# A change to a kernel

A Trainium2 kernel in raw Bass. Each change is traced through the code before it is run; then its result is given, and at the end why.

## The inputs

From the reference program:

~~~python
D_MODEL = 1024
BATCH = 1
SEQ = 2048
DEPTH = 1
DEC_BATCH = 1
DEC_SEQ = 32
PAST_LEN = 1024
CHUNK = 64
MIX_WIDTH = D_MODEL
MLSTM_WIDTH = MIX_WIDTH // 2
MLSTM_HEADS = 4
QK_DIM = MLSTM_WIDTH // MLSTM_HEADS
V_DIM = MLSTM_WIDTH // MLSTM_HEADS
ATT_WIDTH = MIX_WIDTH - MLSTM_WIDTH
ATT_HEADS = 8
ATT_HEAD_DIM = ATT_WIDTH // ATT_HEADS
KV_HEADS = 2
GQA_GROUP = ATT_HEADS // KV_HEADS
WINDOW = 128
WINDOW_CHUNKS = WINDOW // CHUNK
D_FF = 4 * D_MODEL
PLE_DIM = 256
EPS = 1e-6
PROJ_SIZES = (MLSTM_WIDTH, MLSTM_WIDTH, MLSTM_WIDTH, MLSTM_WIDTH, MLSTM_HEADS, MLSTM_HEADS,
              ATT_WIDTH, KV_HEADS * ATT_HEAD_DIM, KV_HEADS * ATT_HEAD_DIM)
PROJ_WIDTH = sum(PROJ_SIZES)
kernel_name = "hymba_mlstm_swa_sink_alibi_stream_step"
_drawn_inputs = setup_inputs
def setup_inputs(seed: int = 0) -> dict:
    key = jax.random.key(seed)
    ks = jax.random.split(key, 24)
    nrm = lambda k, shape, scale: jax.random.normal(k, shape, jnp.float32) * scale
    w_keep = min(WINDOW, PAST_LEN)
    return {
        "x_prompt": nrm(ks[0], (BATCH, SEQ, D_MODEL), 1.0),
        "x_sample": nrm(ks[1], (DEC_BATCH, DEC_SEQ, D_MODEL), 1.0),
        "cache_swa_k": nrm(ks[2], (DEPTH, DEC_BATCH, w_keep, KV_HEADS, ATT_HEAD_DIM), 1.0),
        "cache_swa_v": nrm(ks[3], (DEPTH, DEC_BATCH, w_keep, KV_HEADS, ATT_HEAD_DIM), 1.0),
        "state_mlstm_c": nrm(ks[4], (DEPTH, DEC_BATCH, MLSTM_HEADS, QK_DIM, V_DIM), 0.1),
        "state_mlstm_n": nrm(ks[5], (DEPTH, DEC_BATCH, MLSTM_HEADS, QK_DIM), 0.1),
        "state_mlstm_m": nrm(ks[6], (DEPTH, DEC_BATCH, MLSTM_HEADS), 1.0),
        "p_prompt": nrm(ks[7], (DEPTH, BATCH, SEQ, PLE_DIM), 1.0),
        "p_sample": nrm(ks[8], (DEPTH, DEC_BATCH, DEC_SEQ, PLE_DIM), 1.0),
        "g_mix": 1.0 + nrm(ks[9], (DEPTH, D_MODEL), 0.02),
        "w_in": nrm(ks[10], (DEPTH, D_MODEL, PROJ_WIDTH), D_MODEL ** -0.5),
        "b_igate": nrm(ks[11], (DEPTH, MLSTM_HEADS), 0.1),
        "b_fgate": 3.0 + nrm(ks[12], (DEPTH, MLSTM_HEADS), 0.1),
        "g_head": 1.0 + nrm(ks[13], (DEPTH, MLSTM_WIDTH), 0.02),
        "attn_sinks": nrm(ks[14], (DEPTH, ATT_HEADS), 0.5),
        "w_out": nrm(ks[15], (DEPTH, MIX_WIDTH, D_MODEL), MIX_WIDTH ** -0.5),
        "g_mlp": 1.0 + nrm(ks[16], (DEPTH, D_MODEL), 0.02),
        "w_up": nrm(ks[17], (DEPTH, D_MODEL, D_FF), D_MODEL ** -0.5),
        "w_down": nrm(ks[18], (DEPTH, D_FF, D_MODEL), D_FF ** -0.5),
        "g_ple": 1.0 + nrm(ks[19], (DEPTH, D_MODEL), 0.02),
        "w_ple_gate": nrm(ks[20], (DEPTH, D_MODEL, D_MODEL), D_MODEL ** -0.5),
        "w_ple_proj": nrm(ks[21], (DEPTH, PLE_DIM, D_MODEL), PLE_DIM ** -0.5),
        "g_final": 1.0 + nrm(ks[22], (D_MODEL,), 0.02),
    }
def setup_inputs(seed=0):
    import zlib
    import numpy as np
    out = dict(_drawn_inputs(seed))
    spreads = {}
    factors = {'g_head': 7.795, 'attn_sinks': 8.0, 'g_mlp': 3.424, 'g_ple': 8.0, 'g_final': 2.821}
    for name, (base, spread) in spreads.items():
        noise = np.random.default_rng([zlib.crc32(name.encode()), seed]).standard_normal(out[name].shape)
        drawn = base * np.exp(spread * noise) if base else spread * noise
        out[name] = __import__('jax').numpy.asarray(drawn.astype(out[name].dtype))
    for name, factor in factors.items():
        out[name] = (out[name] * factor).astype(out[name].dtype)
    return out
~~~

## The kernel

This version passes the check below. Parts that the changes do not touch are left out, as marked.

~~~python
from contextlib import ExitStack
from typing import NamedTuple
import concourse.bass as bass
from concourse import mybir
F32 = mybir.dt.float32
F32R = mybir.dt.float32r
ALU = mybir.AluOpType
ACT = mybir.ActivationFunctionType
AX = mybir.AxisListType
P = 128
D = 1024
KC = D // P
SEQ, DEC = 2048, 32
NT = SEQ // P
TOK = SEQ + DEC
HEADS, QK = 4, 128
# ... lines 17 to 19 left out
Q_COL = GATE_COL + 2 * HEADS
AH, KVH, HD = 8, 2, 64
GRP = AH // KVH
# ... lines 23 to 25 left out
FF = 4 * D
PLE = 256
EPS = 1e-6
MASKED = -1e30
MLP_BLOCK = 256
NB = 512
# ... lines 32 to 35 left out
def tile_at(i, slot):
    return Tile(i, slot, DEC if isinstance(i, int) and i == NT else P)
def reached(eng, sem, count):
    if isinstance(count, int) and count <= 0:
        return
    eng.wait_ge(sem, count)
def all_of(eng, sem, i, per=1):
    reached(eng, sem, (i + 1) * per)
def slot_loaded(eng, sems, t):
    reached(eng, sems[t.slot], t.i * 8 + 16 - 8 * t.slot)
def rounds(eng, body, last):
    for r in range(3):
        body(r, r % 2)
    with eng.Fori(0, (NT - 6) // 2) as turn:
        body(turn * 2 + 3, 1)
        body(turn * 2 + 4, 0)
    for r in range(NT - 3, last + 1):
        body(r, r % 2)
def exists(i):
    return not isinstance(i, int) or 0 <= i <= NT
def split_product(eng, out, lhs, rhs, chunks, first=True, last=True):
    (lh, ll), (rh, rl) = lhs, rhs
    for k in chunks:
        f, e = first and k == chunks[0], last and k == chunks[-1]
        eng.matmul(out, lh(k), rh(k), start=f, stop=False)
        eng.matmul(out, lh(k), rl(k), start=False, stop=False)
        ins = eng.matmul(out, ll(k), rh(k), start=False, stop=e)
    return ins
def token_rows(eng, i, n):
    return slice(i * P, i * P + n) if isinstance(i, int) else bass.ds(eng.snap(i * P), n)
def norm_rows(dve, sem, rooted, i, x, gain, out, stats, ms):
    base = i * NORM
    groups = 2 * D // NB
    for c in range(D // NB):
        ins = dve.bn_stats(stats[:, c, :], x[:, c * NB:(c + 1) * NB])
    ins.then_inc(sem, 1)
    by_group = stats.rearrange("p c (g s) -> p (c g) s", s=3)
    mean, spread = by_group[:, :, 1], by_group[:, :, 2]
    dve.wait_ge(sem, base + 1)
    dve.tensor_tensor(ms[:, 0:groups], mean, mean, ALU.mult).then_inc(sem, 1)
    dve.wait_ge(sem, base + 2)
    dve.scalar_tensor_tensor(ms[:, 0:groups], ms[:, 0:groups], float(D // groups), spread, ALU.mult, ALU.add).then_inc(sem, 1)
    dve.wait_ge(sem, base + 3)
    dve.reduce_sum(ms[:, 4:5], ms[:, 0:groups], AX.X).then_inc(sem, 1)
    dve.wait_ge(sem, base + 4)
    dve.tensor_scalar(ms[:, 5:6], ms[:, 4:5], 1.0 / D, EPS, ALU.mult, ALU.add).then_inc(sem, 1)
    all_of(dve, rooted, i)
    dve.scalar_tensor_tensor(out, x, ms[:, 6:7], gain, ALU.mult, ALU.mult).then_inc(sem, 1)
# ... lines 84 to 89 stand in the diff
    pool.wait_ge(made, 1)
    pool.affine_select(out=ident, in_=ident, compare_op=ALU.not_equal, fill=1.0, base=0,
                       pattern=[[-1, P]], channel_multiplier=1).then_inc(made, 1)
def mlstm_phase(nc, x_prompt, x_sample, g_mix, w_in, b_igate, b_fgate, g_head, state_c, state_n, state_m,
                mixed, out_c, out_n, out_m):
    MC = Q_COL
    PIECES = 4
    PC = MC // PIECES
    with ExitStack() as ctx:
        def sb(name, shape, dt=F32):
            return ctx.enter_context(nc.sbuf_tensor("m_" + name, shape, dt))
        def ps(name, shape):
            return ctx.enter_context(nc.psum_tensor("m_" + name, shape, F32))
        def sem(name):
            return ctx.enter_context(nc.semaphore("m_" + name))
        w_hi, w_lo = sb("w_hi", [P, KC, MC], F32R), sb("w_lo", [P, KC, MC], F32R)
        w_raw = sb("w_raw", [P, 2, PC])
        x = sb("x", [P, 2, D])
        hT_hi, hT_lo = sb("hT_hi", [P, 2, KC, P], F32R), sb("hT_lo", [P, 2, KC, P], F32R)
        gmix = sb("gmix", [P, D])
        q, k = sb("q", [P, 2, MW]), sb("k", [P, 2, MW])
# ... lines 111 to 117 left out
        ident = sb("ident", [P, P])
# ... lines 119 to 125 left out
        cols = sb("cols", [P, 16])
        stats, ms = sb("stats", [P, 2, 6]), sb("ms", [P, 8])
        minus_half = sb("minus_half", [P, HEADS])
# ... lines 129 to 139 left out
        ident_made, consts_in, const_sb, dec_in = sem("ident_made"), sem("consts_in"), sem("const_sb"), sem("dec_in")
        w_in_sem, w_hi_made, w_lo_made = [sem("w_raw0"), sem("w_raw1")], sem("w_hi_made"), sem("w_lo_made")
        x_in, normed, h_turned = [sem("x_in0"), sem("x_in1")], sem("normed"), sem("h_turned")
        h_hi, h_lo, rooted, heads_rooted = sem("h_hi"), sem("h_lo"), sem("rooted"), sem("heads_rooted")
        gates_ps, gates_sb, rows_ps, row_step, row_act = (sem(n) for n in ("gates_ps", "gates_sb", "rows_ps", "row_step", "row_act"))
        q_ps, k_ps, v_ps, o_ps = (sem(n) for n in ("q_ps", "k_ps", "v_ps", "o_ps"))
        q_sb, k_sb, v_sb, o_sb = (sem(n) for n in ("q_sb", "k_sb", "v_sb", "o_sb"))
        cols_ps, cols_sb, masked, decayed = (sem(n) for n in ("cols_ps", "cols_sb", "masked", "decayed"))
        qk_turned, qT_sb, kT_sb, q_scaled, k_scaled = (sem(n) for n in ("qk_turned", "qT_sb", "kT_sb", "q_scaled", "k_scaled"))
        qs_turned, qsT_sb, scores_ps, state_ps = (sem(n) for n in ("qs_turned", "qsT_sb", "scores_ps", "state_ps"))
        weighted, C_made, C_moved, num_ps, squared, fin_step, out_done, state_out = (
            sem(n) for n in ("weighted", "C_made", "C_moved", "num_ps", "squared", "fin_step", "out_done", "state_out"))
# ... lines 152 to 155 left out
        def _(sp):
            sp.dma_start(x[:, 0, :], x_prompt[0:P, :]).then_inc(x_in[0], 16)
            sp.dma_start(x[:, 1, :], x_prompt[P:2 * P, :]).then_inc(x_in[1], 16)
            sp.dma_start(gmix[:], g_mix.partition_broadcast(P)).then_inc(consts_in, 16)
            sp.dma_start(gbias[:, 0:1], b_igate.rearrange("(h a) -> h a", a=1)).then_inc(consts_in, 16)
            sp.dma_start(gbias[:, 1:2], b_fgate.rearrange("(h a) -> h a", a=1)).then_inc(consts_in, 16)
            sp.dma_start(ghead[:], g_head.partition_broadcast(P)).then_inc(consts_in, 16)
# ... lines 163 to 165 left out
            for n in range(PIECES * KC):
                c, col, raw = n // PIECES, n % PIECES * PC, n % 2
                reached(sp, w_lo_made, n - 1)
                sp.dma_start(w_raw[:, raw, :], w_in[c * P:(c + 1) * P, col:col + PC]).then_inc(w_in_sem[raw], 16)
            def body(r, slot):
                j = r - 1
                if exists(r + 2):
                    nxt = tile_at(r + 2, slot)
                    src = x_sample if nxt.n < P else x_prompt[token_rows(sp, nxt.i, P), :]
                    all_of(sp, h_turned, r)
                    sp.dma_start(x[0:nxt.n, nxt.slot, :], src).then_inc(x_in[nxt.slot], 16)
                if exists(j):
                    t = tile_at(j, 1 - slot)
                    dst = mixed[token_rows(sp, j, t.n), :]
                    all_of(sp, fin_step, j, FIN_STEPS)
                    sp.dma_start(dst, heads_out[0:t.n, :]).then_inc(out_done, 16)
                if isinstance(j, int) and j >= NT - 1:
                    which = j - (NT - 1)
                    all_of(sp, C_made, j)
                    all_of(sp, row_step, j, ROW_STEPS)
                    n = tile_at(j, 0).n
                    sp.dma_start(out_c[which].rearrange("h d v -> d h v"), C_new[:, :, 0:QK]).then_inc(state_out, 16)
                    sp.dma_start(out_n[which].rearrange("h d -> d h"), C_new[:, :, QK], allow_slow_non_contiguous=True).then_inc(state_out, 16)
                    sp.dma_start(out_m[which].rearrange("(h a) -> h a", a=1), m_rows[:, j % 2, n - 1:n]).then_inc(state_out, 16)
            rounds(sp, body, NT + 1)
            sp.wait_ge(out_done, 16 * (NT + 1))
            sp.wait_ge(state_out, 16 * 6)
        @block.gpsimd
        def _(pool):
# ... lines 195 to 199 left out
            pool.memset(minus_half[:], -0.5).then_inc(ident_made, 1)
            pool.wait_ge(ident_made, 5)
            def root(t):
                norm_root(pool, normed, rooted, t.i, ms[0:t.n], minus_half[0:t.n, 0:1])
            root(tile_at(0, 0))
            root(tile_at(1, 1))
            def body(r, slot):
                if exists(r + 2):
                    root(tile_at(r + 2, slot))
                if exists(r - 1):
                    m = tile_at(r - 1, 1 - slot).n
                    reached(pool, fin_step, (r - 1) * FIN_STEPS + 6)
                    pool.tensor_tensor(fin[0:m, 3, :], fin[0:m, 6, :], minus_half[0:m, :], ALU.pow).then_inc(heads_rooted, 1)
            rounds(pool, body, NT + 1)
        @block.scalar
        def _(act):
            def split_h(t):
                all_of(act, h_turned, t.i)
                all_of(act, o_ps, t.i - 2)
                act.activation(hT_hi[:, t.slot, :, 0:t.n], turned[:, :, 0:t.n], ACT.Copy).then_inc(h_hi, 1)
            split_h(tile_at(0, 0))
            for n in range(PIECES * KC):
                c, col, raw = n // PIECES, n % PIECES * PC, n % 2
                act.wait_ge(w_in_sem[raw], 16 * (n // 2 + 1))
                act.activation(w_hi[:, c, col:col + PC], w_raw[:, raw, :], ACT.Copy).then_inc(w_hi_made, 1)
# ... lines 225 to 370 left out
        def _(dve):
            def norm(t):
                slot_loaded(dve, x_in, t)
                xt = x[0:t.n, t.slot, :]
                norm_rows(dve, normed, rooted, t.i, xt, gmix[0:t.n, :], xt, stats[0:t.n], ms[0:t.n])
# ... lines 376 to 390 left out
            for n in range(PIECES * KC):
                c, col, raw = n // PIECES, n % PIECES * PC, n % 2
# ... lines 393 to 488 left out
def attention_phase(nc, x_prompt, x_sample, g_mix, w_in, sinks, w_out, cache_k, cache_v, mixed, x_mid,
                    out_k, out_v):
    QKV = AW + 2 * KVW
    PREV, CUR = 0, 1
    SCALE = HD ** -0.5
    with ExitStack() as ctx:
        def sb(name, shape, dt=F32):
            return ctx.enter_context(nc.sbuf_tensor("a_" + name, shape, dt))
        def ps(name, shape):
            return ctx.enter_context(nc.psum_tensor("a_" + name, shape, F32))
        def sem(name):
            return ctx.enter_context(nc.semaphore("a_" + name))
        def sems(names):
            return [sem(n) for n in names.split()]
        wa_hi, wa_lo = sb("wa_hi", [P, KC, QKV], F32R), sb("wa_lo", [P, KC, QKV], F32R)
        wo_hi, wo_lo = sb("wo_hi", [P, KC, D], F32R), sb("wo_lo", [P, KC, D], F32R)
        w_raw = sb("w_raw", [P, 2, D])
        x, x_sum = sb("x", [P, 2, D]), sb("x_sum", [P, 2, D])
        gmix = sb("gmix", [P, D])
        hT_hi, hT_lo = sb("hT_hi", [P, 2, KC, P], F32R), sb("hT_lo", [P, 2, KC, P], F32R)
# ... lines 509 to 522 left out
        ident = sb("ident", [P, P])
        stats, ms, minus_half = sb("stats", [P, 2, 6]), sb("ms", [P, 8]), sb("minus_half", [P, 1])
# ... lines 525 to 528 left out
        made, consts_in, const_sb, cache_turned, cache_out, last_out = sems("made consts_in const_sb cache_turned cache_out last_out")
        w_in_sem, (w_hi_made, w_lo_made) = sems("w_raw0 w_raw1"), sems("w_hi_made w_lo_made")
        x_in, heads_loaded, x_sum_in = sems("x_in0 x_in1"), sems("heads_in0 heads_in1"), sems("x_sum_in0 x_sum_in1")
        normed, rooted, h_turned, h_hi, h_lo = sems("normed rooted h_turned h_hi h_lo")
# ... lines 533 to 537 left out
        W_PIECES = 2 * KC
# ... lines 539 to 546 left out
        def _(sp):
# ... lines 548 to 553 left out
            for n in range(W_PIECES):
                c, raw = n % KC, n % 2
# ... lines 556 to 594 left out
            def root(t):
                norm_root(pool, normed, rooted, t.i, ms[0:t.n], minus_half[0:t.n])
            root(tile_at(0, 0))
            root(tile_at(1, 1))
            def body(r, slot):
                if exists(r + 2):
                    root(tile_at(r + 2, slot))
# ... lines 602 to 654 left out
        def _(pe):
            pe.wait_ge(made, 2)
            def turn(t, src, done):
                for c in range(KC):
                    ins = pe.transpose(turned[:, c, 0:t.n], src(c), ident[0:t.n, 0:t.n])
                ins.then_inc(done, 1)
# ... lines 661 to 667 left out
            def project_out(half, chunks):
                cols = slice(half * NB, (half + 1) * NB)
# ... lines 670 to 698 left out
            first, second = range(KC // 2), range(KC // 2, KC)
# ... lines 700 to 771 left out
        def _(dve):
            def norm(t):
                slot_loaded(dve, x_in, t)
                xt = x[0:t.n, t.slot, :]
                norm_rows(dve, normed, rooted, t.i, xt, gmix[0:t.n, :], xt, stats[0:t.n], ms[0:t.n])
            def split(i, hi_made, lo, hi, n, lo_made):
                all_of(dve, hi_made, i)
                dve.tensor_tensor(lo, turned[:, :, 0:n], hi, ALU.subtract).then_inc(lo_made, 1)
# ... lines 780 to 797 left out
            def divide(t, g):
# ... lines 799 to 807 left out
                dst = att[0:n, t.slot, g * GRP * HD:(g + 1) * GRP * HD].rearrange("p (h d) -> p h d", h=GRP)
                dve.tensor_tensor(dst, out_ps[g][0:n, 0:GRP * HD].rearrange("p (h d) -> p h d", h=GRP),
                                  f(DEN).unsqueeze(2).to_broadcast([n, GRP, HD]), ALU.mult).then_inc(averaged, 1)
            def add(t, half):
                cols = slice(half * NB, (half + 1) * NB)
# ... lines 813 to 830 left out
            for n in range(W_PIECES):
                c, raw = n % KC, n % 2
                hi, lo, width = (wa_hi, wa_lo, QKV) if n < KC else (wo_hi, wo_lo, D)
# ... lines 834 to 866 left out
def mlp_phase(nc, x_mid, g_mlp, w_up, w_down, x_mlp):
    BLOCKS = FF // MLP_BLOCK
    FC = MLP_BLOCK // P
    HALF = NT // 2
    GT = 4
    GW = GT * P
    TOKENS = HALF * P + DEC
    with ExitStack() as ctx:
        def sb(name, shape, dt=F32):
            return ctx.enter_context(nc.sbuf_tensor("f_" + name, shape, dt))
        def ps(name, shape):
            return ctx.enter_context(nc.psum_tensor("f_" + name, shape, F32))
        def sems(names):
            return [ctx.enter_context(nc.semaphore("f_" + n)) for n in names.split()]
        acc = sb("acc", [P, HALF + 1, D])
        h_even = sb("h", [P, D])
        hT_hi, hT_lo = sb("hT_hi", [P, KC, TOKENS], F32R), sb("hT_lo", [P, KC, TOKENS], F32R)
# ... lines 884 to 886 left out
        raw = sb("raw", [P, 2, D])
# ... lines 888 to 891 left out
        ident = sb("ident", [P, P])
        stats, ms, minus_half = sb("stats", [P, 2, 6]), sb("ms", [P, 8]), sb("minus_half", [P, 1])
        up_ps = [ps("up0", [P, FC, GW]), ps("up1", [P, FC, GW])]
        down_ps = [ps("down0", [P, D]), ps("down1", [P, D])]
        raw_in, (w_hi_made, w_lo_made) = sems("raw_in0 raw_in1"), sems("w_hi_made w_lo_made")
        made, gain_in, acc_out, cleared = sems("made gain_in acc_out cleared")
        acc_in = sems(" ".join(f"acc_in{n}" for n in range(HALF + 1)))
        normed, rooted, h_turned, h_hi, h_lo = sems("normed rooted h_turned h_hi h_lo")
        up_done, rectified, squared, u_hi, u_lo, down_done, added = sems("up_done rectified squared u_hi u_lo down_done added")
        PIECES = 8
# ... lines 902 to 915 left out
        def blocks(eng, half, body):
            first, last = half * BLOCKS, (half + 1) * BLOCKS - 1
# ... lines 918 to 924 left out
        def _(sp):
            def load_weights(first_col, b):
                up = w_up[:, first_col].rearrange("(n c p) f -> n p c f", n=2, p=P)
                down = w_down[first_col, :].rearrange("(n p) d -> n p d", p=P)
                for n in range(4):
                    dst = raw[:, n % 2, :]
# ... lines 931 to 941 left out
            for half in (0, 1):
                def body(b, slot, nxt):
                    if nxt is None:
                        return
                    if isinstance(nxt, int):
                        c = nxt % BLOCKS * MLP_BLOCK
                        load_weights(slice(c, c + MLP_BLOCK), nxt)
                    else:
                        load_weights(bass.ds((nxt - half * BLOCKS) * MLP_BLOCK, MLP_BLOCK), nxt)
                blocks(sp, half, body)
                for n, t in tiles(half):
                    reached(sp, added, down_count(half, (half + 1) * BLOCKS - 1, n))
                    sp.dma_start(x_mlp[token_rows(sp, t.i, t.n), :], acc[0:t.n, n, :]).then_inc(acc_out, 16)
# ... lines 955 to 959 left out
            sp.wait_ge(acc_out, 16 * (NT + 1))
        @block.gpsimd
        def _(pool):
            make_identity(pool, ident[:], made)
            pool.memset(minus_half[:], -0.5).then_inc(made, 1)
            pool.wait_ge(made, 3)
# ... lines 966 to 969 left out
        def _(act):
            def weights_hi(b, slot):
                for n in range(4):
                    reached(act, raw_in[n % 2], b * 32 + 16 * (n // 2 + 1))
                    act.activation(quarter(slot, n, up_hi, down_hi), raw[:, n % 2, :], ACT.Copy).then_inc(w_hi_made, 1)
            weights_hi(0, 0)
            for half in (0, 1):
                for n, t in tiles(half):
                    all_of(act, h_turned, t.i)
                    act.activation(hT_hi[:, :, n * P:n * P + t.n], up_ps[n % 2].rearrange("p c (a t) -> p (c a) t", t=P)[:, :, 0:t.n],
                                   ACT.Copy).then_inc(h_hi, 1)
                def body(b, slot, nxt):
                    for g, (n0, places, width) in enumerate(groups(half)):
                        count = up_count(half, b, g)
                        reached(act, up_done, count)
                        reached(act, u_lo, count - 1)
                        act.activation(u[:, :, 0:width], up_ps[g % 2][:, :, 0:width], ACT.Relu).then_inc(rectified, 1)
                        reached(act, squared, count)
                        reached(act, down_done, down_count(half, b - 1, n0 + places - 1))
                        dst = uT_hi[:, g] if g < 2 else us_hi[:, :, 0:DEC]
                        act.activation(dst, u[:, :, 0:width], ACT.Copy).then_inc(u_hi, 1)
                    if nxt is not None:
                        weights_hi(nxt, 1 - slot)
                blocks(act, half, body)
        @block.tensor
        def _(pe):
            pe.wait_ge(made, 2)
            pe.wait_ge(cleared, 1)
            for half in (0, 1):
                for n, t in tiles(half):
# ... lines 1000 to 1002 left out
                    dst = up_ps[n % 2].rearrange("p c (a t) -> p (c a) t", t=P)
                    for c in range(KC):
                        ins = pe.transpose(dst[:, c, 0:t.n], h[t.i % 2][0:t.n, c * P:(c + 1) * P], ident[0:t.n, 0:t.n])
                    ins.then_inc(h_turned, 1)
                all_of(pe, h_lo, tiles(half)[-1][1].i)
                def body(b, slot, nxt):
                    reached(pe, w_lo_made, b * PIECES + 4)
                    for g, (n0, places, width) in enumerate(groups(half)):
                        if g == 2:
                            reached(pe, rectified, up_count(half, b, 0))
                        cols = slice(n0 * P, n0 * P + width)
                        for f in range(FC):
                            fc = slice(f * P, (f + 1) * P)
                            ins = split_product(pe, up_ps[g % 2][:, f, 0:width],
                                                (lambda c: up_hi[:, slot, c, fc], lambda c: up_lo[:, slot, c, fc]),
                                                (lambda c: hT_hi[:, c, cols], lambda c: hT_lo[:, c, cols]), range(KC))
                        ins.then_inc(up_done, 1)
                    reached(pe, w_lo_made, b * PIECES + PIECES)
                    for g, (n0, places, width) in enumerate(groups(half)):
                        reached(pe, u_lo, up_count(half, b, g))
                        for n in range(n0, n0 + places):
                            if n >= 2:
                                reached(pe, added, down_count(half, b, n - 2))
                            else:
                                last = HALF - 2 if not half or n else HALF
                                reached(pe, added, down_count(half, b - 1, last if n == 0 else HALF - 1))
                            for c in range(D // NB):
                                cols = slice(c * NB, (c + 1) * NB)
# ... lines 1031 to 1035 left out
                                ins = split_product(pe, down_ps[n % 2][:, cols], lhs,
                                                    (lambda f: down_hi[:, slot, f, cols], lambda f: down_lo[:, slot, f, cols]), range(FC))
# ... lines 1038 to 1040 left out
        def _(dve):
            def weights_lo(b, slot, piece):
                n, cols = piece // 2, slice(piece % 2 * NB, (piece % 2 + 1) * NB)
                if piece % 2 == 0:
                    reached(dve, w_hi_made, b * 4 + n + 1)
                dve.tensor_tensor(quarter(slot, n, up_lo, down_lo)[:, cols], raw[:, n % 2, cols],
                                  quarter(slot, n, up_hi, down_hi)[:, cols], ALU.subtract).then_inc(w_lo_made, 1)
# ... lines 1048 to 1050 left out
            for half in (0, 1):
                def norm(n, t):
                    dve.wait_ge(acc_in[n], 16 * (half + 1) if n < HALF else 16)
                    all_of(dve, h_turned, t.i - 2)
                    norm_rows(dve, normed, rooted, t.i, acc[0:t.n, n, :], gmlp[0:t.n, :], h[t.i % 2][0:t.n, :], stats[0:t.n], ms[0:t.n])
                def split_h(n, t):
                    all_of(dve, h_hi, t.i)
                    dve.tensor_tensor(hT_lo[:, :, n * P:n * P + t.n], up_ps[n % 2].rearrange("p c (a t) -> p (c a) t", t=P)[:, :, 0:t.n],
                                      hT_hi[:, :, n * P:n * P + t.n], ALU.subtract).then_inc(h_lo, 1)
                for k, (n, t) in enumerate(tiles(half)):
                    norm(n, t)
# ... lines 1062 to 1064 left out
                        for piece in range(PIECES):
                            weights_lo(0, 0, piece)
                split_h(*tiles(half)[-1])
                def body(b, slot, nxt):
                    for g, (n0, places, width) in enumerate(groups(half)):
                        count = up_count(half, b, g)
                        part = u[:, :, 0:width]
                        reached(dve, rectified, count)
                        dve.tensor_tensor(part, part, part, ALU.mult).then_inc(squared, 1)
                        reached(dve, u_hi, count)
                        hi, lo = (uT_hi[:, g], uT_lo[:, g]) if g < 2 else (us_hi[:, :, 0:DEC], us_lo[:, :, 0:DEC])
                        dve.tensor_tensor(lo, part, hi, ALU.subtract).then_inc(u_lo, 1)
                    for n, t in tiles(half):
                        reached(dve, down_done, down_count(half, b, n))
                        first = isinstance(b, int) and b == half * BLOCKS
                        reached(dve, added, down_count(half, b - 1, n) if not first else 0)
                        if first:
                            all_of(dve, normed, t.i, NORM)
                        dve.tensor_tensor(acc[0:t.n, n, :], acc[0:t.n, n, :], down_ps[n % 2][0:t.n, :], ALU.add).then_inc(added, 1)
                        if nxt is not None and n < PIECES:
                            weights_lo(nxt, 1 - slot, n)
# ... lines 1086 to 1091 stand in the diff
        def ps(name, shape):
            return ctx.enter_context(nc.psum_tensor("e_" + name, shape, F32))
        def sems(names):
# ... lines 1095 to 1254 stand in the diff
    mixed = nc.dram_tensor("mixed_heads", [TOK, MW], F32, kind="Internal").ap()
    mlstm_phase(nc, x_prompt[0], x_sample[0], g_mix[0], w_in[0], b_igate[0], b_fgate[0], g_head[0],
                state_c[0, 0], state_n[0, 0], state_m[0, 0], mixed,
                (pc[0, 0], sc[0, 0]), (pn[0, 0], sn[0, 0]), (pm[0, 0], sm[0, 0]))
    flat = lambda a: a[0, 0].rearrange("w h d -> w (h d)")
    x_mid = nc.dram_tensor("x_after_mixers", [TOK, D], F32, kind="Internal").ap()
    attention_phase(nc, x_prompt[0], x_sample[0], g_mix[0], w_in[0], sinks[0], w_out[0], flat(cache_k), flat(cache_v),
                    mixed, x_mid, (flat(pk), flat(sk)), (flat(pv), flat(sv)))
    x_mlp = nc.dram_tensor("x_after_mlp", [TOK, D], F32, kind="Internal").ap()
    mlp_phase(nc, x_mid, g_mlp[0], w_up[0], w_down[0], x_mlp)
    ple_phase(nc, x_mlp, p_prompt[0, 0], p_sample[0, 0], g_ple[0], w_ple_gate[0], w_ple_proj[0], g_final, y_prompt[0], y_sample[0])
_INS = ["x_prompt", "x_sample", "cache_swa_k", "cache_swa_v", "state_mlstm_c", "state_mlstm_n", "state_mlstm_m",
        "p_prompt", "p_sample", "g_mix", "w_in", "b_igate", "b_fgate", "g_head", "attn_sinks", "w_out", "g_mlp",
        "w_up", "w_down", "g_ple", "w_ple_gate", "w_ple_proj", "g_final"]
_STATE = [(1, 1, HEADS, QK, QK), (1, 1, HEADS, QK), (1, 1, HEADS)]
_WINDOW = (1, 1, P, KVH, HD)
_OUTS = [(1, SEQ, D), (1, DEC, D), _WINDOW, _WINDOW, *_STATE, _WINDOW, _WINDOW, *_STATE]
def kernel(**inputs):
    import numpy as _np
    import concourse.bacc as _bacc
# ... lines 1275 to 1287 left out
~~~

## The check

Each version is built for the chip and then run in the instruction-level simulator with its race detector on. The run must end, and the outputs must be finite and agree with the reference within bounds. A version can fail by a data race, a semaphore race, a deadlock, NaN or inf, wrong values, a read of memory that it has not written, or a refusal by the build. The simulator fills memory that was never written with NaN and refuses most reads of bytes that still belong to an earlier tile. The race detector takes semaphore waits and drains, with what follows from them, as order. Queue order serves between TensorE's matmuls and transposes, except in the row-tile case below; on another engine it does not order a compute instruction's write after an earlier compute instruction's read, whatever the distance. It also counts as data races, when nothing orders them, two engines on one PSUM bank and 32-partition quadrant, reads included; two matmuls from different row tiles of one tiling mode into one bank and quadrant; and two Pool instructions in which different Q7 cores both read or both write the same 16 partitions, the cores being counted from each operand's start partition. A wait on an engine's compute instruction covers its earlier compute instructions. Most reads of SBUF or PSUM bytes last written under another tensor's name are refused, padding included.

## Change 1, to the kernel above

~~~diff
--- before.py
+++ after.py
@@ -84,6 +84,11 @@
 def norm_root(pool, sem, rooted, i, ms, minus_half):
     reached(pool, sem, i * NORM + 5)
     pool.tensor_tensor(ms[:, 6:7], ms[:, 5:6], minus_half, ALU.pow).then_inc(rooted, 1)
+def sums_root(pool, summed, rooted, i, ms, constants):
+    all_of(pool, summed, i)
+    pool.tensor_tensor(ms[:, 1:2], ms[:, 0:1], constants[:, 0:1], ALU.add).then_inc(rooted, 1)
+    reached(pool, rooted, i * 2 + 1)
+    pool.tensor_tensor(ms[:, 2:3], ms[:, 1:2], constants[:, 1:2], ALU.pow).then_inc(rooted, 1)
 NORM = 6
 def make_identity(pool, ident, made):
     pool.memset(ident, 0.0).then_inc(made, 1)
@@ -1086,6 +1091,8 @@
                 blocks(dve, half, body)
 def ple_phase(nc, x_mlp, p_prompt, p_sample, g_ple, w_gate, w_proj, g_final, y_prompt, y_sample):
     PC = PLE // P
+    W_PIECES = KC + PC
+    SLOTS = 4
     with ExitStack() as ctx:
         def sb(name, shape, dt=F32):
             return ctx.enter_context(nc.sbuf_tensor("e_" + name, shape, dt))
@@ -1095,160 +1102,200 @@
             return [ctx.enter_context(nc.semaphore("e_" + n)) for n in names.split()]
         wg_hi, wg_lo = sb("wg_hi", [P, KC, D], F32R), sb("wg_lo", [P, KC, D], F32R)
         wp_hi, wp_lo = sb("wp_hi", [P, PC, D], F32R), sb("wp_lo", [P, PC, D], F32R)
-        w_raw = sb("w_raw", [P, 2, D])
-        x, h, y, gate = sb("x", [P, 2, D]), sb("h", [P, 2, D]), sb("y", [P, 2, D]), sb("gate", [P, D])
-        p = sb("p", [P, 2, PLE])
+        w_raw = sb("w_raw", [P, W_PIECES, D])
+        x, p = sb("x", [P, SLOTS, D]), sb("p", [P, SLOTS, PLE])
+        h, y, gate = sb("h", [P, 2, D]), sb("y", [P, 2, D]), sb("gate", [P, D])
         gple, gfinal = sb("gple", [P, D]), sb("gfinal", [P, D])
         hT_hi, hT_lo = sb("hT_hi", [P, 2, KC, P], F32R), sb("hT_lo", [P, 2, KC, P], F32R)
         pT_hi, pT_lo = sb("pT_hi", [P, 2, PC, P], F32R), sb("pT_lo", [P, 2, PC, P], F32R)
         ident = sb("ident", [P, P])
-        stats, ms = sb("stats", [P, 2, 2, 6]), sb("ms", [P, 2, 8])
-        minus_half = sb("minus_half", [P, 1])
+        ms, ms_final = sb("ms", [P, 2, 3]), sb("ms_final", [P, 2, 3])
+        constants = sb("constants", [P, 2])
         turned, p_turned_ps = ps("turned", [P, KC, P]), ps("p_turned", [P, 4, P])
         gate_ps, ple_ps = ps("gate_ps", [P, D]), ps("ple_ps", [P, D])
-        made, gains_in, w_hi_made, w_lo_made, y_out = sems("made gains_in w_hi_made w_lo_made y_out")
-        w_in_sem, x_in, p_in = sems("w_raw0 w_raw1"), sems("x_in0 x_in1"), sems("p_in0 p_in1")
-        normed, rooted, finished, final_rooted = sems("normed rooted finished final_rooted")
+        made, gple_in, gfinal_in, w_hi_made, w_lo_made = sems("made gple_in gfinal_in w_hi_made w_lo_made")
+        y_out = sems("y_out0 y_out1")
+        w_in_sem = sems("w_in0 w_in1 w_in2 w_in3 w_in4")
+        tile_in = sems("tile_in0 tile_in1 tile_in2 tile_in3")
+        summed, rooted, normed = sems("summed rooted normed")
+        final_summed, final_rooted, finished = sems("final_summed final_rooted finished")
         h_turned, h_hi, h_lo, p_turned, p_hi, p_lo = sems("h_turned h_hi h_lo p_turned p_hi p_lo")
         gate_done, ple_done, gated, mixed_in, x_new = sems("gate_done ple_done gated mixed_in x_new")
-        W_PIECES = KC + PC
+        def rounds_of_four(eng, body, last):
+            first, turns = 3, (NT - 6) // 4
+            for r in range(first):
+                body(r, r % SLOTS)
+            with eng.Fori(0, turns) as turn:
+                for k in range(SLOTS):
+                    body(turn * SLOTS + (first + k), (first + k) % SLOTS)
+            for r in range(first + turns * SLOTS, last + 1):
+                body(r, r % SLOTS)
+        def in_slot(eng, r, slot):
+            reached(eng, tile_in[slot], r * 8 + 8 * (4 - slot))
         block = ctx.enter_context(nc.Block())
         @block.sync
         def _(sp):
             def load(r, slot):
                 t = tile_at(r, slot)
-                src = x_mlp[token_rows(sp, r, t.n), :]
-                sp.dma_start(x[0:t.n, slot, :], src).then_inc(x_in[slot], 16)
+                sp.dma_start(x[0:t.n, slot, :], x_mlp[token_rows(sp, r, t.n), :]).then_inc(tile_in[slot], 16)
                 src = p_sample if t.n < P else p_prompt[token_rows(sp, r, P), :]
-                sp.dma_start(p[0:t.n, slot, :], src).then_inc(p_in[slot], 16)
+                sp.dma_start(p[0:t.n, slot, :], src).then_inc(tile_in[slot], 16)
             load(0, 0)
-            sp.dma_start(gple[:], g_ple.partition_broadcast(P)).then_inc(gains_in, 16)
-            sp.dma_start(gfinal[:], g_final.partition_broadcast(P)).then_inc(gains_in, 16)
-            load(1, 1)
-            for n in range(W_PIECES):
-                raw = n % 2
-                reached(sp, w_lo_made, n - 1)
-                src = w_gate[n * P:(n + 1) * P, :] if n < KC else w_proj[(n - KC) * P:(n - KC + 1) * P, :]
-                sp.dma_start(w_raw[:, raw, :], src).then_inc(w_in_sem[raw], 16)
-            def body(r, slot):
-                if exists(r - 1):
-                    t = tile_at(r - 1, 1 - slot)
-                    all_of(sp, finished, t.i, NORM)
+            sp.dma_start(gple[:], g_ple.partition_broadcast(P)).then_inc(gple_in, 16)
+            for n in range(0, W_PIECES, 2):
+                src = w_gate[n * P:(n + 2) * P, :] if n < KC else w_proj
+                sp.dma_start(w_raw[:, n:n + 2, :], src.rearrange("(c p) d -> p c d", p=P)).then_inc(w_in_sem[n // 2], 16)
+                if n == 2:
+                    load(1, 1)
+            sp.dma_start(gfinal[:], g_final.partition_broadcast(P)).then_inc(gfinal_in, 16)
+            def body(r, slot):
+                if exists(r - 2):
+                    t = tile_at(r - 2, slot % 2)
                     dst = y_sample if t.n < P else y_prompt[token_rows(sp, t.i, P), :]
-                    sp.dma_start(dst, y[0:t.n, t.slot, :]).then_inc(y_out, 16)
-                if exists(r - 1) and exists(r + 1):
-                    load(r + 1, 1 - slot)
-            rounds(sp, body, NT + 1)
-            sp.wait_ge(y_out, 16 * (NT + 1))
+                    all_of(sp, finished, t.i)
+                    sp.dma_start(dst, y[0:t.n, t.slot, :]).then_inc(y_out[t.slot], 16)
+                if exists(r + 2):
+                    load(r + 2, (slot + 2) % SLOTS)
+            rounds_of_four(sp, body, NT + 2)
+            for slot in (0, 1):
+                sp.wait_ge(y_out[slot], 16 * (NT // 2 + 1 - slot))
         @block.gpsimd
         def _(pool):
             make_identity(pool, ident[:], made)
-            pool.memset(minus_half[:], -0.5).then_inc(made, 1)
-            pool.wait_ge(made, 3)
-            def root(t, sem, root_made, which):
-                norm_root(pool, sem, root_made, t.i, ms[0:t.n, which], minus_half[0:t.n])
-            root(tile_at(0, 0), normed, rooted, 0)
+            pool.memset(constants[:, 0:1], EPS).then_inc(made, 1)
+            pool.memset(constants[:, 1:2], -0.5).then_inc(made, 1)
+            pool.wait_ge(made, 4)
             def body(r, slot):
                 if exists(r + 1):
-                    root(tile_at(r + 1, 1 - slot), normed, rooted, 0)
-                if exists(r):
-                    root(tile_at(r, slot), finished, final_rooted, 1)
-            rounds(pool, body, NT)
+                    t = tile_at(r + 1, (slot + 1) % 2)
+                    sums_root(pool, summed, rooted, t.i, ms[0:t.n, t.slot], constants[0:t.n])
+                if exists(r - 1):
+                    t = tile_at(r - 1, (slot + 1) % 2)
+                    sums_root(pool, final_summed, final_rooted, t.i, ms_final[0:t.n, t.slot], constants[0:t.n])
+            body(-1, SLOTS - 1)
+            rounds_of_four(pool, body, NT + 1)
         @block.scalar
         def _(act):
-            def split(t):
-                all_of(act, h_turned, t.i)
-                all_of(act, gate_done, t.i - 2)
+            def sum_x(r, slot):
+                t = tile_at(r, slot % 2)
+                in_slot(act, r, slot)
+                all_of(act, h_turned, r - 2)
+                all_of(act, rooted, r - 2, 2)
+                act.activation(h[0:t.n, t.slot, :], x[0:t.n, slot, :], ACT.Square, scale=D ** -0.5,
+                               accum_out=ms[0:t.n, t.slot, 0:1]).then_inc(summed, 1)
+            def split(r, slot):
+                t = tile_at(r, slot % 2)
+                all_of(act, h_turned, r)
+                all_of(act, gate_done, r - 2)
                 act.activation(hT_hi[:, t.slot, :, 0:t.n], turned[:, :, 0:t.n], ACT.Copy).then_inc(h_hi, 1)
-                all_of(act, p_turned, t.i)
-                all_of(act, ple_done, t.i - 2)
+                all_of(act, p_turned, r)
+                all_of(act, ple_done, r - 2)
                 act.activation(pT_hi[:, t.slot, :, 0:t.n], p_turned_ps[:, 0:PC, 0:t.n], ACT.Copy).then_inc(p_hi, 1)
+            sum_x(0, 0)
             for n in range(W_PIECES):
-                raw = n % 2
-                act.wait_ge(w_in_sem[raw], 16 * (n // 2 + 1))
+                act.wait_ge(w_in_sem[n // 2], 16)
                 dst, c = (wg_hi, n) if n < KC else (wp_hi, n - KC)
-                act.activation(dst[:, c, :], w_raw[:, raw, :], ACT.Copy).then_inc(w_hi_made, 1)
-                if n == 1:
-                    split(tile_at(0, 0))
-            def body(r, slot):
+                act.activation(dst[:, c, :], w_raw[:, n, :], ACT.Copy).then_inc(w_hi_made, 1)
+                if n == 0:
+                    split(0, 0)
+            def body(r, slot):
+                before = tile_at(r - 1, (slot + 1) % 2)
+                m = before.n
+                if exists(r - 1):
+                    all_of(act, gate_done, r - 1)
+                    all_of(act, x_new, r - 2)
+                    act.activation(gate[0:m, :], gate_ps[0:m, :], ACT.Sigmoid).then_inc(gated, 1)
                 if exists(r + 1):
-                    split(tile_at(r + 1, 1 - slot))
-                t = tile_at(r, slot)
-                all_of(act, gate_done, r)
-                all_of(act, mixed_in, r - 1)
-                act.activation(gate[0:t.n, :], gate_ps[0:t.n, :], ACT.Sigmoid).then_inc(gated, 1)
-            rounds(act, body, NT)
+                    sum_x(r + 1, (slot + 1) % SLOTS)
+                if exists(r - 1):
+                    all_of(act, x_new, r - 1)
+                    all_of(act, final_rooted, r - 3, 2)
+                    slot_loaded(act, y_out, tile_at(r - 3, before.slot))
+                    act.activation(y[0:m, before.slot, :], x[0:m, (slot + 3) % SLOTS, :], ACT.Square, scale=D ** -0.5,
+                                   accum_out=ms_final[0:m, before.slot, 0:1]).then_inc(final_summed, 1)
+                if exists(r + 1):
+                    split(r + 1, (slot + 1) % SLOTS)
+            rounds_of_four(act, body, NT + 1)
         @block.tensor
         def _(pe):
             pe.wait_ge(made, 2)
-            def turn(t):
-                all_of(pe, normed, t.i, NORM)
-                all_of(pe, h_lo, t.i - 1)
+            def turn(r, slot):
+                t = tile_at(r, slot % 2)
+                all_of(pe, normed, r)
+                all_of(pe, h_lo, r - 1)
                 for c in range(KC):
                     ins = pe.transpose(turned[:, c, 0:t.n], h[0:t.n, t.slot, c * P:(c + 1) * P], ident[0:t.n, 0:t.n])
                 ins.then_inc(h_turned, 1)
-                slot_loaded(pe, p_in, t)
-                all_of(pe, p_lo, t.i - 1)
+                in_slot(pe, r, slot)
+                all_of(pe, p_lo, r - 1)
                 for c in range(PC):
-                    ins = pe.transpose(p_turned_ps[:, c, 0:t.n], p[0:t.n, t.slot, c * P:(c + 1) * P], ident[0:t.n, 0:t.n])
+                    ins = pe.transpose(p_turned_ps[:, c, 0:t.n], p[0:t.n, slot, c * P:(c + 1) * P], ident[0:t.n, 0:t.n])
                 ins.then_inc(p_turned, 1)
-            turn(tile_at(0, 0))
-            pe.wait_ge(w_lo_made, W_PIECES)
-            def body(r, slot):
+            turn(0, 0)
+            def body(r, slot):
+                s = slot % 2
                 all_of(pe, h_lo, r)
-                all_of(pe, p_lo, r)
                 all_of(pe, gated, r - 1)
                 for c in range(D // NB):
                     cols = slice(c * NB, (c + 1) * NB)
-                    ins = split_product(pe, gate_ps[:, cols], (lambda k: hT_hi[:, slot, k, :], lambda k: hT_lo[:, slot, k, :]),
-                                        (lambda k: wg_hi[:, k, cols], lambda k: wg_lo[:, k, cols]), range(KC))
+                    for n in range(KC):
+                        if isinstance(r, int) and r == 0 and c == 0:
+                            pe.wait_ge(w_lo_made, n + 1)
+                        ins = split_product(pe, gate_ps[:, cols], (lambda k: hT_hi[:, s, k, :], lambda k: hT_lo[:, s, k, :]),
+                                            (lambda k: wg_hi[:, k, cols], lambda k: wg_lo[:, k, cols]), [n], n == 0, n == KC - 1)
                     if c == 0 and exists(r + 1):
-                        turn(tile_at(r + 1, 1 - slot))
+                        turn(r + 1, (slot + 1) % SLOTS)
                 ins.then_inc(gate_done, 1)
+                all_of(pe, p_lo, r)
                 all_of(pe, mixed_in, r - 1)
+                if isinstance(r, int) and r == 0:
+                    pe.wait_ge(w_lo_made, W_PIECES)
                 for c in range(D // NB):
                     cols = slice(c * NB, (c + 1) * NB)
-                    ins = split_product(pe, ple_ps[:, cols], (lambda k: pT_hi[:, slot, k, :], lambda k: pT_lo[:, slot, k, :]),
+                    ins = split_product(pe, ple_ps[:, cols], (lambda k: pT_hi[:, s, k, :], lambda k: pT_lo[:, s, k, :]),
                                         (lambda k: wp_hi[:, k, cols], lambda k: wp_lo[:, k, cols]), range(PC))
                 ins.then_inc(ple_done, 1)
-            rounds(pe, body, NT)
+            rounds_of_four(pe, body, NT)
         @block.vector
         def _(dve):
-            def norm(t):
-                slot_loaded(dve, x_in, t)
-                all_of(dve, h_turned, t.i - 2)
-                norm_rows(dve, normed, rooted, t.i, x[0:t.n, t.slot, :], gple[0:t.n, :], h[0:t.n, t.slot, :], stats[0:t.n, 0], ms[0:t.n, 0])
-            def split(t):
-                all_of(dve, h_hi, t.i)
+            def norm(r, slot):
+                t = tile_at(r, slot % 2)
+                all_of(dve, rooted, r, 2)
+                dve.scalar_tensor_tensor(h[0:t.n, t.slot, :], x[0:t.n, slot, :], ms[0:t.n, t.slot, 2:3],
+                                         gple[0:t.n, :], ALU.mult, ALU.mult).then_inc(normed, 1)
+            def split(r, slot):
+                t = tile_at(r, slot % 2)
+                all_of(dve, h_hi, r)
                 dve.tensor_tensor(hT_lo[:, t.slot, :, 0:t.n], turned[:, :, 0:t.n], hT_hi[:, t.slot, :, 0:t.n], ALU.subtract).then_inc(h_lo, 1)
-                all_of(dve, p_hi, t.i)
+                all_of(dve, p_hi, r)
                 dve.tensor_tensor(pT_lo[:, t.slot, :, 0:t.n], p_turned_ps[:, 0:PC, 0:t.n], pT_hi[:, t.slot, :, 0:t.n], ALU.subtract).then_inc(p_lo, 1)
-            dve.wait_ge(gains_in, 32)
-            norm(tile_at(0, 0))
+            dve.wait_ge(gple_in, 16)
+            norm(0, 0)
             for n in range(W_PIECES):
-                raw = n % 2
                 hi, lo, c = (wg_hi, wg_lo, n) if n < KC else (wp_hi, wp_lo, n - KC)
                 dve.wait_ge(w_hi_made, n + 1)
-                dve.tensor_tensor(lo[:, c, :], w_raw[:, raw, :], hi[:, c, :], ALU.subtract).then_inc(w_lo_made, 1)
-                if n == 1:
-                    split(tile_at(0, 0))
-            norm(tile_at(1, 1))
-            def body(r, slot):
+                dve.tensor_tensor(lo[:, c, :], w_raw[:, n, :], hi[:, c, :], ALU.subtract).then_inc(w_lo_made, 1)
+                if n == 0:
+                    split(0, 0)
+            dve.wait_ge(gfinal_in, 16)
+            def body(r, slot):
+                before = tile_at(r - 1, (slot + 1) % 2)
+                m, s = before.n, before.slot
+                xb = x[0:m, (slot + 3) % SLOTS, :]
+                if exists(r - 1):
+                    all_of(dve, ple_done, r - 1)
+                    all_of(dve, gated, r - 1)
+                    dve.tensor_tensor(gate[0:m, :], gate[0:m, :], ple_ps[0:m, :], ALU.mult).then_inc(mixed_in, 1)
+                    all_of(dve, mixed_in, r - 1)
+                    dve.tensor_tensor(xb, xb, gate[0:m, :], ALU.add).then_inc(x_new, 1)
                 if exists(r + 1):
-                    split(tile_at(r + 1, 1 - slot))
-                t = tile_at(r, slot)
-                n = t.n
-                all_of(dve, ple_done, r)
-                all_of(dve, gated, r)
-                dve.tensor_tensor(h[0:n, slot, :], gate[0:n, :], ple_ps[0:n, :], ALU.mult).then_inc(mixed_in, 1)
-                all_of(dve, mixed_in, r)
-                dve.tensor_tensor(x[0:n, slot, :], x[0:n, slot, :], h[0:n, slot, :], ALU.add).then_inc(x_new, 1)
-                all_of(dve, x_new, r)
-                reached(dve, y_out, (r - 1) * 16)
-                norm_rows(dve, finished, final_rooted, r, x[0:n, slot, :], gfinal[0:n, :], y[0:n, slot, :], stats[0:n, 1], ms[0:n, 1])
-                if exists(r + 2):
-                    norm(tile_at(r + 2, slot))
-            rounds(dve, body, NT)
+                    norm(r + 1, (slot + 1) % SLOTS)
+                if exists(r - 1):
+                    all_of(dve, final_rooted, r - 1, 2)
+                    dve.scalar_tensor_tensor(y[0:m, s, :], xb, ms_final[0:m, s, 2:3], gfinal[0:m, :], ALU.mult, ALU.mult).then_inc(finished, 1)
+                if exists(r + 1):
+                    split(r + 1, (slot + 1) % SLOTS)
+            rounds_of_four(dve, body, NT + 1)
 def build(nc, x_prompt, x_sample, cache_k, cache_v, state_c, state_n, state_m, p_prompt, p_sample,
           g_mix, w_in, b_igate, b_fgate, g_head, sinks, w_out, g_mlp, w_up, w_down, g_ple,
           w_ple_gate, w_ple_proj, g_final, y_prompt, y_sample, pk, pv, pc, pn, pm, sk, sv, sc, sn, sm):
~~~

### Trace

1. Hunks in order.
 - `sums_root`: new Pool helper, an add then a pow on `ms` columns 0, 1, 2, two `rooted` increments per tile.
 - `ple_phase` header: `W_PIECES` = 10, `SLOTS` = 4.
 - Tensors: `w_raw` holds ten pieces, `x` and `p` four slots; `stats` is gone; `ms_final`, `constants` are new.
 - Semaphores: `tile_in` per slot, five `w_in_sem`, two `y_out`, separate `summed`/`final_summed` and roots.
 - `rounds_of_four` and `in_slot`.
 - SP: loads two tiles ahead, stores two behind, weights in pairs.
 - Pool: two roots per round. ACT: Square sums with `accum_out`, sigmoid one round late. PE: per-chunk weight waits. DVE: norm is one multiply, finish is delayed.

2. Space. Per partition: wg 65536, wp 16384, `w_raw` 40960, `x` 16384, `p` 4096, `h`+`y`+`gate` 20480, gains 8192, hT 16384, pT 4096, `ident` 512, small tensors 56. The sum is 193080 bytes, about 188.6 KiB, against roughly 208 KiB usable by the Trainium skill's SBUF page. PSUM stays at 2+1+2+2 = 7 banks.

3. Loop indices. `turns` = (16-6)//4 = 2, so the loop covers r = 3..10 with slot (3+k)%4 = r%4. The tail begins at 11, and 11%4 = 3. The last r is 18 on SP, 17 on Pool, ACT and DVE, 16 on PE. Inside the loop r+2 is at most 12, so the short tile 16 never falls under a runtime index.

4. `in_slot` counts. A slot gets 32 per tile from two DMAs. Tile 0: 0+32 = 32. Tile 3: 24+8 = 32. Tile 4, slot 0: 32+32 = 64. Tile 16: 128+32 = 160, the fifth use. Could a later load help meet an earlier wait? Tile r+4 is loaded after `finished` of r, which follows ACT's and PE's waits on tile r. Each wait needs the full sum, so no partial mixture satisfies it.

5. Reuse of an `x`/`p` slot. SP body r waits `finished` for r-2, then loads r+2 into the same slot. DVE's write of y for r-2 waited `final_rooted`, behind ACT's final Square of that x; DVE's own reads precede it. For `p`, DVE waited `ple_done` of r-2, and PE issues its transposes of p before that matmul group. Rounds 0 and 1 load slots 2 and 3 afresh. Closed.

6. Weights. n = 0,2,4,6 take 256 rows of `w_gate`; n = 8 takes all 256 rows of `w_proj`; the rearranged shape is [128,2,1024], equal to `w_raw[:, n:n + 2, :]`. Each has its own semaphore. ACT waits `w_in_sem[n // 2]` at 16, DVE waits `w_hi_made` at n+1. No slot of `w_raw` is reused, so the removed `reached(sp, w_lo_made, n - 1)` guards nothing now. PE waits `w_lo_made` n+1 at r = 0, c = 0, then 10 before the projection. start falls only on n == 0 and stop only on n == KC-1, so the split into single chunks accumulates correctly.

7. `ms` for tile r. ACT writes column 0 after `all_of(act, rooted, r - 2, 2)`: tile 2 waits for 2, both Pool operations of tile 0. Does Pool overwrite column 2 while DVE still reads tile r-2's? ACT's sum also waits `h_turned` r-2, PE waited `normed` r-2, and Pool waits `summed` r. The chain holds. Pool's add to pow is ordered by `reached(pool, rooted, i * 2 + 1)`: counts 1, 3, ..., 33. The column-1 write after an old pow read goes through the same ACT wait. `constants` is complete after `made` 4; identity counts 1 and 2 come earlier on the same engine.

8. `ms_final` and `y`. ACT's Square uses y as scratch for tile r-1. It waits `slot_loaded(act, y_out, tile_at(r - 3, before.slot))`: r = 3 gives 16 on slot 0, r = 4 gives 8+16-8 = 16 on slot 1, r = 5 gives 32 on slot 0. Rounds 1 and 2 give 0 and are skipped. That store followed `finished` of r-3, so DVE's read of `ms_final` column 2 is also over before Pool rewrites it. DVE's write over the scratch waits `final_rooted`. The closing SP waits are 16*9 and 16*8, for nine even and eight odd tiles.

9. `h` and `gate`. `sum_x` dumps squares into h after `h_turned` r-2, and DVE overwrites them after `rooted` r. `gate` gets the sigmoid after `x_new` r-2, the last read of the former contents. DVE multiplies in place after `gated`, waits `mixed_in`, then adds into x. The in-place x write after DVE's own norm read of the tile is ordered through `normed`, PE, and `ple_done`. ACT's early Square read of x precedes `summed`, hence `rooted` and that norm. The final multiply's read of x follows `x_new` through ACT and Pool.

10. PSUM. `turned` of r+1 waits `h_lo` r, which follows ACT's copy; `p_turned_ps` waits `p_lo`; `gate_ps` waits `gated` r-1; `ple_ps` waits `mixed_in` r-1. DVE's read of `turned` waits `h_hi`, so ACT and DVE do not share a bank unordered. `hT_hi` of r waits `gate_done` r-2, itself after `h_lo` r-2. Moving `all_of(pe, p_lo, r)` below the gate still precedes every pT read. Tile 16 reads old columns 32..127 of slot 0, written by tile 14 under the same name.

11. Deadlock at the start. ACT sums 0, Pool roots 0, DVE norms 0, PE turns 0. ACT converts piece 0, splits 0; DVE makes piece 0 and splits 0; the remaining weights follow. ACT sums 1 in body 0, Pool roots 1, DVE norms 1, PE turns 1 after c == 0. ACT and DVE split 1; PE ends projection 0. Body 1: sigmoid 0, `sum_x(2)`; DVE mixes 0 and then norms 2 after Pool's root 2; Pool then takes final 0 from ACT's Square, and DVE finishes 0. ACT splits 2 after PE's `turn(2)`, which needed `normed` 2 and `p_lo` 1 only. No cycle appears.

12. A middle trip and the end. In body 5, ACT needs `gate_done` 4, sums 6 (loaded by SP body 4 after `finished` 2), squares 4 after y store 2; SP body 4 performs that store first. At r = 16, `exists(17)` is false on all engines; at 17 ACT, DVE and Pool close tile 16, and SP body 18 stores it.

13. Values and operands. Square with scale 1/32 sums to mean x²; EPS is added and the power -0.5 taken, the same norm as before. All sums are fp32. Pool touches SBUF only. The Trainium skill's ScalarE page allows an accumulator output with an immediate scale.

14. Forecast. No fault was found. The riskiest access is ACT's scratch write into `y` beside the outgoing store, closed by `slot_loaded(act, y_out, tile_at(r - 3, before.slot))`. What remains is the builder's handling of a loop body twice as long, which the lines do not show. A pass is expected.

Verdict before the run: it passes the check (chance of passing: 88 in 100).

### Result

The version passed the check.

## Why change 1 passed

A near version failed with a semaphore race:

~~~text
SemaphoreRace: Activation (I-11026) waits for semaphore $227 e_y_out >= 224, which can be met by SP (I-10574) (incremented it to 224) and also by SP (I-10576) (incremented it to 240): on hardware the wait may pass after either.
~~~

From that version to this one:

~~~diff
--- before.py
+++ after.py
@@ -1114,5 +1114,6 @@
         turned, p_turned_ps = ps("turned", [P, KC, P]), ps("p_turned", [P, 4, P])
         gate_ps, ple_ps = ps("gate_ps", [P, D]), ps("ple_ps", [P, D])
-        made, gple_in, gfinal_in, w_hi_made, w_lo_made, y_out = sems("made gple_in gfinal_in w_hi_made w_lo_made y_out")
+        made, gple_in, gfinal_in, w_hi_made, w_lo_made = sems("made gple_in gfinal_in w_hi_made w_lo_made")
+        y_out = sems("y_out0 y_out1")
         w_in_sem = sems("w_in0 w_in1 w_in2 w_in3 w_in4")
         tile_in = sems("tile_in0 tile_in1 tile_in2 tile_in3")
@@ -1153,9 +1154,10 @@
                     dst = y_sample if t.n < P else y_prompt[token_rows(sp, t.i, P), :]
                     all_of(sp, finished, t.i)
-                    sp.dma_start(dst, y[0:t.n, t.slot, :]).then_inc(y_out, 16)
+                    sp.dma_start(dst, y[0:t.n, t.slot, :]).then_inc(y_out[t.slot], 16)
                 if exists(r + 2):
                     load(r + 2, (slot + 2) % SLOTS)
             rounds_of_four(sp, body, NT + 2)
-            sp.wait_ge(y_out, 16 * (NT + 1))
+            for slot in (0, 1):
+                sp.wait_ge(y_out[slot], 16 * (NT // 2 + 1 - slot))
         @block.gpsimd
         def _(pool):
@@ -1209,5 +1211,5 @@
                     all_of(act, x_new, r - 1)
                     all_of(act, final_rooted, r - 3, 2)
-                    reached(act, y_out, (r - 2) * 16)
+                    slot_loaded(act, y_out, tile_at(r - 3, before.slot))
                     act.activation(y[0:m, before.slot, :], x[0:m, (slot + 3) % SLOTS, :], ACT.Square, scale=D ** -0.5,
                                    accum_out=ms_final[0:m, before.slot, 0:1]).then_inc(final_summed, 1)
~~~

The weakest place was the reuse of `y` as ACT's scratch while stores of `y` are in flight. ACT's Square for tile r-1 overwrites the slot that tile r-3 was stored from, so it must know that this one DMA has ended.

In the near version every store incremented one semaphore, `y_out`, and ACT waited `reached(act, y_out, (r - 2) * 16)`. At 224 that is r = 16: the stores of tiles 0 to 13 are needed, and tile 14's store, which brings 240, may already be in flight. That store waits only for `finished` of tile 14; nothing holds it until ACT has passed its wait or until tile 13's store has ended. The message names this pair: increments to 224 and to 240 can each meet the wait.

The passing version counts per slot: `.then_inc(y_out[t.slot], 16)` and `slot_loaded(act, y_out, tile_at(r - 3, before.slot))`. At r = 16 ACT waits for `y_out[1]` at 13*8+16-8 = 112, seven stores. The eighth on that slot, tile 15, needs `finished` of 15, which follows ACT's own later Square through `final_rooted`. The deciding rule is in the message; the Trainium skill's DMA page gives the same ground, that DMAs in flight on one semaphore can fill each other's count.

On a chip. No chip run of this version is shown, and a pass in the simulator leaves that open.

The trace in hindsight. Step 8 decided it: it quoted the per-slot wait and its counts 16, 16, 32, which recount correctly, as do the closing 16*9 and 16*8. It showed that the needed store is counted, but did not ask whether the next store on the same slot could meet the wait early; step 4 put that question only to `tile_in`. Step 14 again named this access and its line.

One step is short: step 11 says `turn(2)` needed `normed` 2 and `p_lo` 1 "only", but the lines also wait for `h_lo` 1 and for tile 2's load, and PE's body 1 waits for `gated` 0 before it. None of these depends on `turn(2)`, so its finding of no cycle stands. The 193080 bytes, the `in_slot` values and the loop bounds recount as stated. The result settles step 14's doubt about the longer loop body. No step rested on a left-out line.

To carry over. When a change lets DMAs of two buffer slots be in flight together, check for each wait on their completion semaphore that every DMA it does not count is ordered after the wait or after the DMAs it counts; one semaphore per slot gives that where the slot's next DMA depends on the waiter.
